# Hi/lo split of the S5 output moved from ScalarE to VectorE, with the first GLU weight split hoisted and the first GLU trip peeled

A Trainium2 kernel in raw Bass, reviewed for correctness before it was run.

## The reference

~~~python
import math
import jax, jax.numpy as jnp
from jax import lax
import numpy as np
D_MODEL = 1024
BATCH = 1
SEQ = 1024
DEPTH = 1
DEC_BATCH = 1
DEC_SEQ = 512
PAST_LEN = 128
D_S5 = D_MODEL // 2
S5_GROUP = 16
S5_GROUPS = D_S5 // S5_GROUP
S5_STATE = 64
N_DIR = 2
D_CONV = D_MODEL // 2
CONV_WIDTH = 3
N_MEM = 256
XATTN_HEADS = 4
XATTN_HEAD_DIM = D_MODEL // XATTN_HEADS
D_FF = -(-8 * D_MODEL // (3 * 256)) * 256
N_GATES = 2
D_IN = D_S5 + 3 * D_CONV + N_GATES * D_MODEL
EPS = 1e-6
DT_MIN = 1e-3
DT_MAX = 1e-1
kernel_name = "hybrid_s5_shortconv_memxattn_encoder"
def rmsnorm(x, g):
    xf = x.astype(jnp.float32)
    r = lax.rsqrt(jnp.mean(xf * xf, axis=-1, keepdims=True) + EPS)
    return (xf * r * g.astype(jnp.float32)).astype(x.dtype)
def s5_combine(e1, e2):
    a1, b1 = e1
    a2, b2 = e2
    return a1 * a2, a2 * b1 + b2
def s5_direction(u, a_re, a_im, log_dt, b_re, b_im, c_re, c_im, reverse):
    f32 = jnp.float32
    A = lax.complex(a_re.astype(f32), a_im.astype(f32))
    dt = jnp.exp(log_dt.astype(f32))[:, None]
    A_bar = jnp.exp(A * dt)
    Bm = lax.complex(b_re.astype(f32), b_im.astype(f32))
    B_bar = ((A_bar - 1.0) / A)[..., None] * Bm
    Cm = lax.complex(c_re.astype(f32), c_im.astype(f32))
    bu = jnp.einsum("gnp,blgp->blgn", B_bar, u.astype(jnp.complex64))
    a = jnp.broadcast_to(A_bar, bu.shape)
    _, h = lax.associative_scan(s5_combine, (a, bu), reverse=reverse, axis=1)
    return jnp.einsum("gpn,blgn->blgp", Cm, h).real
def hybrid_mixer(xn, w_in, b_gate, s5_a_re, s5_a_im, s5_log_dt, s5_b_re, s5_b_im,
                 s5_c_re, s5_c_im, s5_d, w_glu_a, w_glu_b, conv_w, w_conv_out, w_o):
    f32 = jnp.float32
    bsz, L, _ = xn.shape
    proj = jnp.einsum("bld,de->ble", xn, w_in)
    u_s5, x_c, gate_b, gate_c, g = jnp.split(
        proj, [D_S5, D_S5 + D_CONV, D_S5 + 2 * D_CONV, D_S5 + 3 * D_CONV], axis=-1)
    gates = jax.nn.sigmoid((g + b_gate).astype(f32))
    u = u_s5.astype(f32).reshape(bsz, L, S5_GROUPS, S5_GROUP)
    y = (s5_direction(u, s5_a_re[0], s5_a_im[0], s5_log_dt[0], s5_b_re[0], s5_b_im[0],
                      s5_c_re[0], s5_c_im[0], reverse=False)
         + s5_direction(u, s5_a_re[1], s5_a_im[1], s5_log_dt[1], s5_b_re[1], s5_b_im[1],
                        s5_c_re[1], s5_c_im[1], reverse=True))
    y = y.reshape(bsz, L, D_S5) + s5_d.astype(f32) * u_s5.astype(f32)
    y = jax.nn.gelu(y).astype(xn.dtype)
    s5_out = (y @ w_glu_a) * jax.nn.sigmoid(y @ w_glu_b)
    z = gate_c * x_c
    zp = jnp.pad(z, ((0, 0), (1, 1), (0, 0)))
    zc = conv_w[0] * zp[:, :-2] + conv_w[1] * zp[:, 1:-1] + conv_w[2] * zp[:, 2:]
    conv_out = (gate_b * zc) @ w_conv_out
    merged = gates[..., :D_MODEL] * s5_out.astype(f32) + gates[..., D_MODEL:] * conv_out.astype(f32)
    return merged.astype(xn.dtype) @ w_o
def memory_cross_attention(hn, mem, norm_mem_g, w_q, w_kv, w_xo):
    bsz, L, _ = hn.shape
    mn = rmsnorm(mem, norm_mem_g)
    q = (hn @ w_q).reshape(bsz, L, XATTN_HEADS, XATTN_HEAD_DIM)
    k, v = jnp.split(mn @ w_kv, 2, axis=-1)
    k = k.reshape(bsz, N_MEM, XATTN_HEADS, XATTN_HEAD_DIM)
    v = v.reshape(bsz, N_MEM, XATTN_HEADS, XATTN_HEAD_DIM)
    s = jnp.einsum("blhd,bmhd->bhlm", q, k).astype(jnp.float32) * (XATTN_HEAD_DIM ** -0.5)
    p = jax.nn.softmax(s, axis=-1).astype(v.dtype)
    o = jnp.einsum("bhlm,bmhd->blhd", p, v).reshape(bsz, L, D_MODEL)
    return o @ w_xo
def swiglu(hn, w_gate_up, w_down):
    gate, up = jnp.split(hn @ w_gate_up, 2, axis=-1)
    return (jax.nn.silu(gate) * up) @ w_down
def trunk(x, mem, norm_mix_g, w_in, b_gate, s5_a_re, s5_a_im, s5_log_dt, s5_b_re, s5_b_im,
          s5_c_re, s5_c_im, s5_d, w_glu_a, w_glu_b, conv_w, w_conv_out, w_o,
          norm_xattn_g, norm_mem_g, w_q, w_kv, w_xo, norm_ffn_g, w_gate_up, w_down,
          norm_final_g):
    h = x
    for l in range(DEPTH):
        xn = rmsnorm(h, norm_mix_g[l])
        h = h + hybrid_mixer(xn, w_in[l], b_gate[l], s5_a_re[l], s5_a_im[l], s5_log_dt[l],
                             s5_b_re[l], s5_b_im[l], s5_c_re[l], s5_c_im[l], s5_d[l],
                             w_glu_a[l], w_glu_b[l], conv_w[l], w_conv_out[l], w_o[l])
        hn = rmsnorm(h, norm_xattn_g[l])
        h = h + memory_cross_attention(hn, mem, norm_mem_g[l], w_q[l], w_kv[l], w_xo[l])
        hn = rmsnorm(h, norm_ffn_g[l])
        h = h + swiglu(hn, w_gate_up[l], w_down[l])
    return rmsnorm(h, norm_final_g)
def setup_inputs(seed: int = 0) -> dict:
    key = jax.random.key(seed)
    ks = jax.random.split(key, 32)
    f32 = jnp.float32
    nrm = lambda k, shape, scale: jax.random.normal(k, shape, f32) * scale
    gain = lambda k, shape: 1.0 + 0.02 * jax.random.normal(k, shape, f32)
    sd = (DEPTH, N_DIR, S5_GROUPS, S5_STATE)
    n_idx = jnp.arange(S5_STATE, dtype=f32)
    return {
        "x_prompt": nrm(ks[0], (BATCH, SEQ, D_MODEL), 1.0),
        "x_sample": nrm(ks[1], (DEC_BATCH, DEC_SEQ, D_MODEL), 1.0),
        "mem_prompt": nrm(ks[2], (BATCH, N_MEM, D_MODEL), 1.0),
        "mem_sample": nrm(ks[3], (DEC_BATCH, N_MEM, D_MODEL), 1.0),
        "norm_mix_g": gain(ks[4], (DEPTH, D_MODEL)),
        "w_in": nrm(ks[5], (DEPTH, D_MODEL, D_IN), D_MODEL ** -0.5),
        "b_gate": nrm(ks[6], (DEPTH, N_GATES * D_MODEL), 0.01),
        "s5_a_re": -0.5 + 0.01 * jax.random.normal(ks[7], sd, f32),
        "s5_a_im": math.pi * n_idx + 0.01 * jax.random.normal(ks[8], sd, f32),
        "s5_log_dt": jax.random.uniform(ks[9], (DEPTH, N_DIR, S5_GROUPS), f32,
                                        math.log(DT_MIN), math.log(DT_MAX)),
        "s5_b_re": nrm(ks[10], sd + (S5_GROUP,), (2 * S5_GROUP) ** -0.5),
        "s5_b_im": nrm(ks[11], sd + (S5_GROUP,), (2 * S5_GROUP) ** -0.5),
        "s5_c_re": nrm(ks[12], (DEPTH, N_DIR, S5_GROUPS, S5_GROUP, S5_STATE), (2 * S5_STATE) ** -0.5),
        "s5_c_im": nrm(ks[13], (DEPTH, N_DIR, S5_GROUPS, S5_GROUP, S5_STATE), (2 * S5_STATE) ** -0.5),
        "s5_d": nrm(ks[14], (DEPTH, D_S5), 1.0),
        "w_glu_a": nrm(ks[15], (DEPTH, D_S5, D_MODEL), D_S5 ** -0.5),
        "w_glu_b": nrm(ks[16], (DEPTH, D_S5, D_MODEL), D_S5 ** -0.5),
        "conv_w": nrm(ks[17], (DEPTH, CONV_WIDTH, D_CONV), CONV_WIDTH ** -0.5),
        "w_conv_out": nrm(ks[18], (DEPTH, D_CONV, D_MODEL), D_CONV ** -0.5),
        "w_o": nrm(ks[19], (DEPTH, D_MODEL, D_MODEL), D_MODEL ** -0.5),
        "norm_xattn_g": gain(ks[20], (DEPTH, D_MODEL)),
        "norm_mem_g": gain(ks[21], (DEPTH, D_MODEL)),
        "w_q": nrm(ks[22], (DEPTH, D_MODEL, D_MODEL), D_MODEL ** -0.5),
        "w_kv": nrm(ks[23], (DEPTH, D_MODEL, 2 * D_MODEL), D_MODEL ** -0.5),
        "w_xo": nrm(ks[24], (DEPTH, D_MODEL, D_MODEL), D_MODEL ** -0.5),
        "norm_ffn_g": gain(ks[25], (DEPTH, D_MODEL)),
        "w_gate_up": nrm(ks[26], (DEPTH, D_MODEL, 2 * D_FF), D_MODEL ** -0.5),
        "w_down": nrm(ks[27], (DEPTH, D_FF, D_MODEL), D_FF ** -0.5),
        "norm_final_g": gain(ks[28], (D_MODEL,)),
    }
def reference(x_prompt, x_sample, mem_prompt, mem_sample, norm_mix_g, w_in, b_gate,
              s5_a_re, s5_a_im, s5_log_dt, s5_b_re, s5_b_im, s5_c_re, s5_c_im, s5_d,
              w_glu_a, w_glu_b, conv_w, w_conv_out, w_o, norm_xattn_g, norm_mem_g,
              w_q, w_kv, w_xo, norm_ffn_g, w_gate_up, w_down, norm_final_g):
    weights = (norm_mix_g, w_in, b_gate, s5_a_re, s5_a_im, s5_log_dt, s5_b_re, s5_b_im,
               s5_c_re, s5_c_im, s5_d, w_glu_a, w_glu_b, conv_w, w_conv_out, w_o,
               norm_xattn_g, norm_mem_g, w_q, w_kv, w_xo, norm_ffn_g, w_gate_up, w_down,
               norm_final_g)
    y_prompt = trunk(x_prompt, mem_prompt, *weights)
    y_sample = trunk(x_sample, mem_sample, *weights)
    return (y_prompt, y_sample)
_drawn_inputs = setup_inputs
def setup_inputs(seed=0):
    import zlib
    import numpy as np
    out = dict(_drawn_inputs(seed))
    spreads = {}
    factors = {'norm_mix_g': 3.078,
     'b_gate': 8.0,
     's5_a_re': 64.0,
     's5_a_im': 28.424,
     's5_log_dt': 28.944,
     's5_b_re': 39.84,
     's5_b_im': 39.76,
     's5_c_re': 39.848,
     's5_c_im': 39.696,
     'norm_xattn_g': 8.0,
     'norm_mem_g': 8.0,
     'norm_ffn_g': 15.174,
     'norm_final_g': 7.449}
    for name, (base, spread) in spreads.items():
        noise = np.random.default_rng([zlib.crc32(name.encode()), seed]).standard_normal(out[name].shape)
        drawn = base * np.exp(spread * noise) if base else spread * noise
        out[name] = __import__('jax').numpy.asarray(drawn.astype(out[name].dtype))
    for name, factor in factors.items():
        out[name] = (out[name] * factor).astype(out[name].dtype)
    return out
~~~

## The kernel before

This version passed the check below.

Parts that the change does not touch are left out, as marked.

~~~python
import math
import concourse.bass as bass
from concourse import mybir
F32 = mybir.dt.float32
F32R = mybir.dt.float32r
I32 = mybir.dt.int32
ALU = mybir.AluOpType
ACT = mybir.ActivationFunctionType
AX = mybir.AxisListType
P = 128
D = 1024
KT = D // P
T_PROMPT, T_SAMPLE = 1024, 512
T = T_PROMPT + T_SAMPLE
BLK = 512
NB = T // BLK
NMEM = 256
M2 = 2 * NMEM
HEADS, HD = 4, 256
DH = 512
HT = DH // P
DFF = 2816
FT = DFF // P
EPS = 1e-6
SCALE = HD ** -0.5
GROUPS, GP, NS = 32, 16, 64
GD = 2 * GROUPS
C = 8
NC = T // C
SEG = T_SAMPLE // C
PAIRS = NC // 2
SEG_POS = (0, 2, 1)
LAGS = 2 * C - 1
NPOW = C + 1
SLOTW = 1024
RING = 6
STAGES = [("kv", 16, 1), ("u", 4, 3), ("conv", 12, 3), ("co", 4, 6), ("gate", 16, 3), ("glu", 8, 6),
          ("wo", 8, 3), ("q", 8, 3), ("xo", 16, 2)]
SLOT0, RES0 = {}, {}
_n = _q = 0
for _name, _slots, _per in STAGES:
    SLOT0[_name], RES0[_name] = _n, _q
    _n += _slots
    _q += _slots * _per
SLOT0["ffn"], RES0["ffn"] = _n, _q
CHUNKS = FT // 2
GRP, HB = T // 2, T // 4
RINGF, RAWS = 6, 3
G_STEPS = FT
G_ENTRIES, G_RAWS = 7 * FT + 4 * CHUNKS, 6 * CHUNKS
PAIR0 = 14
SIDE = 2
END_C, END_W = (0, 448), (448, 320)
END_RING = ((4, 5, 0, 1), (2, 3, 6, 7))
D_END, N_END = 2 * CHUNKS - 2, 2 * G_ENTRIES - 8
LAST_ROUND = [NB * h + b for h in range(HEADS) for b in (NB - 2, NB - 1)]
STAGE0 = SIDE
FFN_W = SLOT0["xo"] + KT
XO_SLOTS = 2 * KT
Y_SPLITS = (GROUPS // 4, 3 * GROUPS // 8, GROUPS // 2 - 1)
B11, T2, B21, T3, T1, T4, B22 = range(7)
STAGED = (T1, B11, T3, B22, T2, B21, T4)
OPIECES = (((0, 0, BLK, 0),), ((0, BLK, GRP, 0), (1, 0, 2 * BLK - GRP, GRP - BLK)), ((1, 2 * BLK - GRP, GRP, 0),))
PRODUCTS = ((0, B11), (1, T2), (0, B21), (1, T3), (2, T1), (3, T4), (2, B22))
LOG2E = 1.4426950408889634
LN2_HI, LN2_LO = 0.693359375, -2.12194440e-4
QUAD = 4
S5B_KB = (None, 24, 54, 60, 66, 72, 78, 30)
WROW = 20 * GP
ROW = (NPOW + C) * GP
SCAN_STEPS = T_PROMPT // C - 1
ROUND = 12582912.0
TWO_PI = (6.28125, 0.0019350051879882812, 3.0199159819185e-07)
class Count:
    def __init__(self, sem):
        self.sem, self.n, self.raised = sem, 0, 0
    def up(self, ins, k=1):
        ins.then_inc(self.sem, k)
        self.n = self.n + k
        self.raised += k
        return self.n
    def enter(self, i, each):
        self.base, self.each, self.raised = self.n, each, 0
        self.n = self.base + i * each
    def leave(self, times):
        assert self.raised == self.each, (self.raised, self.each)
        self.n = self.base + times * self.each
def build(nc, io, scratch):
    base = 2048
    assert nc.sbuf_base <= base
# ... lines 91 to 95 left out
    XN = keep("XN", [2, KT, T], F32R)
    WR = keep("WR", [2, SLOTW])
    WHI = keep("WHI", [2, SLOTW], F32R)
    WLO = keep("WLO", [2, SLOTW], F32R)
    RB = keep("RB", [T])
# ... lines 101 to 105 left out
    LR = keep("LR", [GD])
    LI = keep("LI", [GD])
    s5d = keep("s5d", [GROUPS])
    w0 = -(-off[0] // 2048) * 2048
    under = [-(-nc.sbuf_base // 64) * 64]
# ... lines 111 to 120 left out
    K = 1024
    def at(name, kb, shape, dt=F32):
        assert w0 + kb * K + 4 * math.prod(shape) <= nc.sbuf_usable_end, name
        return nc.alloc_sbuf_tensor_at(name, [P] + shape, dt, offset=w0 + int(kb * K))
    MN = at("MN", 0, [2, KT, M2], F32R)
    MEM = at("MEM", 32, [KT, M2])
    XS = [at(f"XS{n}", kb, [T]) for n, kb in enumerate((48, 54, 36, 42))]
    SQ = at("SQ", 60, [2, T])
    ACC = at("ACC", 72, [T])
    MACC = at("MACC", 78, [M2])
    MSQ = at("MSQ", 80, [2, M2])
    KVS = at("KVS", 32, [2, M2])
    VVH, VVL = at("VVH", 78, [4, M2], F32R), at("VVL", 48, [4, M2], F32R)
    RM = at("RM", 84, [M2])
    NT0 = at("NT0", 86, [BLK])
    PA = at("PA", 88, [16, GD])
    BX, BY, CX, CY, BBX, BBY = (at(n, 36 + 2 * i, [GROUPS, GP]) for i, n in
                                enumerate(("BX", "BY", "CX", "CY", "BBX", "BBY")))
    PVR, PVI, PWR, PWI = (at(n, 64.5 + 2.25 * i, [NPOW, GD]) for i, n in
                          enumerate(("PVR", "PVI", "PWR", "PWI")))
    PR, PI = at("PR", 76, [NPOW, GD]), at("PI", 78.25, [NPOW, GD])
    TB = at("TB", 76, [2, 4, ROW])
    TX = at("TX", 85, [4 * NPOW * GP])
    UB = at("UB", 48, [2, C, NC])
    CIN = at("CIN", 0, [HT, 2, T], F32R)
    XC = at("XC", 48, [T + 1])
    Z = at("Z", 54.25, [T + 3])
    TT = at("TT", 60.5, [2, BLK])
    COS = at("COS", 73, [2, T])
    H = at("H", 0, [PAIRS, GD, 2])
    U = at("U", 49, [GROUPS, NC])
    VT = at("VT", 73, [2, 4 * P])
    LL = at("LL", 79, [2, 2, LAGS * GP])
    VN = at("VN", 85, [2, 4, P])
    WK = at("WK", 89, [2, 4, P])
    BBL = at("BBL", 93, [2, 4, GP])
    S1, S2 = at("S1", 91, [2, GD]), at("S2", 92, [2, GD])
    TG = at("TG", 73, [2, BLK])
    GS = at("GS", 77, [T])
    WO, ML = [at("WO0", 83, [QUAD, 2, P])], [at(f"ML{q}", 87 + 2 * q, [QUAD, P]) for q in range(2)]
    YHL = at("YHL", 0, [2, HT, T], F32R)
    YH1 = at("YH1", 73, [2, T], F32R)
    G1L, G2L = at("G1L", 48, [2, T]), at("G2L", 60, [2, T])
    COL = [at(f"COL{n}", kb, [T]) for n, kb in enumerate((0, 24))]
    SB = at("SB", 85, [T])
    HR = at("HR", 0, [KT, T])
    SQ2 = at("SQ2", 48, [2, T])
    ACC2 = at("ACC2", 82, [T])
    NT = at("NT", 88, [BLK])
    QS = at("QS", 66, [2, T])
    XR = at("XR", 66, [2, T])
    KL = at("KL", 48, [2, 2, M2])
    VU = at("VU", 56, [2, 2, 2, 2, P], F32R)
    PB = at("PB", 64, [2, 4, NMEM])
    PT = at("PT", 72, [2, 2, BLK], F32R)
    QL = at("QL", 80, [2, 2, BLK])
    def low(name, kb, shape, dt=F32):
        return nc.alloc_sbuf_tensor_at(name, [P] + shape, dt, offset=base + int(kb * K))
    YL = low("YL", 0, [HT, C, NC])
    WO += [low(f"WO{q}", S5B_KB[q], [QUAD, 2, P]) for q in range(1, GROUPS // QUAD)]
    ML += [low(f"ML{q}", S5B_KB[q] + 4, [QUAD, P]) for q in range(2, GROUPS // QUAD)]
    XH = [low(f"XH{n}", 12 * n, [HT, HB], F32R) for n in range(7)]
    XL = [low(f"XL{n}", 12 * n + 6, [HT, HB], F32R) for n in range(7)]
    XF = [low(f"XF{n}", 12 * n + 6, [HT, HB]) for n in range(7)]
    AF = low("AF", 84, [2, 2, GRP], F32R)
    AF2 = at("AF2", 81, [2, 2, GRP], F32R)
    RINGS = (96, 104, 112, 100, 108, 116)
    EH = [low(f"EH{n}", kb, [BLK], F32R) for n, kb in enumerate(RINGS)]
    EL = [low(f"EL{n}", kb + 2, [BLK], F32R) for n, kb in enumerate(RINGS)]
    SW = [at(f"SW{n}", 48 + 2 * n, [BLK]) for n in range(4)]
    UP1, UP2 = at("UP1", 56, [HB]), at("UP2", 57.5, [HB])
    RAW = [at(f"RAW{n}", 60 + 4 * n, [SLOTW]) for n in range(RAWS)]
    RAWX = at("RAWX", 88.5, [SLOTW])
    S1T, U2T, U3T, G2T, SG1, SG2 = (at(n, 72 + 1.5 * i, [HB]) for i, n in
                                    enumerate(("S1T", "U2T", "U3T", "G2T", "SG1", "SG2")))
    FA, FS = at("FA", 82, [GRP]), at("FS", 85, [GRP])
    EH += [low(f"EH{RINGF + n}", 28 + 4 * n, [BLK], F32R) for n in range(2)]
    EL += [low(f"EL{RINGF + n}", 30 + 4 * n, [BLK], F32R) for n in range(2)]
    FSQ = [low(f"FSQ{b}", 14 * b, [KT, END_W[b]]) for b in range(2)]
    FACC = [low(f"FACC{b}", 24 + 2 * b, [END_W[b]]) for b in range(2)]
    ON = [low(f"ON{g}", 48 * g, [2, KT, GRP], F32R) for g in range(2)]
    SQX = at("SQX", 72, [2, GRP])
    XT1, XT4, XB22 = (at(n, 75 + 6 * i, [HT, HB]) for i, n in enumerate(("XT1", "XT4", "XB22")))
    SF = [at(f"SF{n}", 81 + 1.5 * n, [HB]) for n in range(5)]
    SL = [at(f"SL{n}", 81 + 1.5 * n, [HB], F32R) for n in range(5)]
    SH = [at(f"SH{n}", 88.5 + 1.5 * n, [HB], F32R) for n in range(3)]
    XD = nc.dram_tensor("scratch_XD", (7, 2, P, HT, HB), F32).ap()
    U_d, CO_d, G_d, BB_d, L_d, M_d, Y_d, KV_d, Q_d = (
        scratch[k] for k in ("U", "CO", "G", "BB", "L", "M", "Y", "KV", "Q"))
    W_d = nc.dram_tensor("scratch_VW", (P, GROUPS, 2 * (ROW + GP)), F32).ap()
    K_d = KV_d[0:KT]
    VV_d = [v.rearrange("e p (m d) -> e p m d", d=P) for v in
            (KV_d[KT:2 * KT], nc.dram_tensor("scratch_VR", (KT, P, M2), F32).ap())]
    X_SLOT = {3: 0, 4: 1, 5: 2, 7: 3, 8: 4, 9: 5, 10: 6, 11: 7}
    PS = [nc.alloc_psum_tensor(f"bank{i}", [P, BLK], F32) for i in range(8)]
    sem = {}
    def S(name):
        if name not in sem:
            sem[name] = nc.alloc_semaphore(name)
# ... lines 220 to 224 left out
    res, evac = S("results"), S("evacuated")
    def loop(eng, times):
        return eng.Fori(0, times)
    block = nc.Block()
# ... lines 229 to 243 left out
    def states_from(cols):
        return (cols[:, :, ::2], cols.rearrange("p g (k c) -> p g k c", k=3)[:, :, :, 1:SEG - 1:2],
                cols[:, :, SEG - 1:SEG])
    def y_part(low, k):
        return YHL[:, low, k] if k > 1 else YH1[:, low] if k else XN[:, low, KT - 1]
    def y_block(a, b):
# ... lines 250 to 281 left out
    def _(sp):
# ... lines 283 to 402 left out
        def gate(i, par):
# ... lines 404 to 410 left out
            sp.wait_ge(S("gate_made"), 2 * NB * i + NB * (par + 1))
            sp.dma_start(tile_of(G_d, 2 * i + par), GS[:]).then_inc(S("gate_stored"), 16)
        with loop(nc.sync, 7) as i:
            for par in range(2):
# ... lines 415 to 418 left out
        def load_y(q):
            k, half = q // 2, q % 2
            sp.wait_ge(S(f"y_stored{q % 4}"), 16 * (q // 4 + 1))
            for g in range(4 * half, 4 * half + 4):
                sp.dma_start(YL[GP * g:GP * (g + 1), k], y_rows[8 * k + g]).then_inc(S(f"y_in{k}"), 16)
        for q in range(GROUPS // QUAD):
            load_y(q)
        def glu_loads(j):
# ... lines 427 to 429 left out
            for dst, src in ((COL[b][:], CO_d[j]), (G2L[:, b], G_d[KT + j]), (G1L[:, b], G_d[j])):
                sp.dma_start(dst, src).then_inc(S(f"glu_in{b}"), 16)
        sp.wait_ge(S("gate_stored"), 16 * 2 * KT)
        glu_loads(0)
        for j in range(KT):
# ... lines 435 to 548 left out
    def _(pool):
        step = Count(S("pool_step"))
        def then(ins):
            step.up(ins)
            pool.wait_ge(step.sem, step.n)
        def tt(out, a, b, op):
            then(nc.gpsimd.tensor_tensor(out, a, b, op))
# ... lines 556 to 562 left out
        AR, AI, CR, CI, CIS = (PA[:, j, :] for j in (3, 4, 5, 6, 7))
# ... lines 564 to 644 left out
    def _(pe):
# ... lines 646 to 704 left out
        def first_half_pair(name, ready, ins):
# ... lines 706 to 708 left out
            for k in range(HT):
                if k < HT - 1:
                    pe.wait_ge(*ready(k, NB - 1 if name == "co" else 0))
                for n in range(2 * NB):
                    if k == HT - 1 and n < NB:
                        pe.wait_ge(*ready(k, n))
                    if k == 0 and name == "glu" and n == 4:
                        pe.wait_ge(S("y_made"), GROUPS // 2)
                    last = product(bank(q + n)[:], wts(0, n // NB * HT + k), ins(k, n % NB), k == 0, k == HT - 1)
                    if k == HT - 1:
# ... lines 719 to 833 left out
        for k in range(KT):
            for b in range(NB):
                if k == 0:
                    pe.wait_ge(evac, RES0["glu"] - NB + b - RING + 1)
                last = product(bank(RES0["glu"] - NB + b)[:], wts(1, k), xin(k, b), k == 0, k == KT - 1)
                if k == KT - 1:
# ... lines 840 to 843 left out
        for q in range(GROUPS // QUAD):
            pe.wait_ge(s5b_in(q), 96 if q > 1 else 48)
            for g in range(QUAD):
                it = 2 * q + g // 2
                if g % 2 == 0 and it == 2:
                    pe.wait_ge(evac, RES0["glu"])
                if g % 2 == 0 and it >= 4:
                    pe.wait_ge(S("y_made"), it - 3)
# ... lines 852 to 857 left out
                if g % 2:
                    last.then_inc(S("s5_out"), 1)
        yin = lambda k, b: (y_part(0, k)[:, blk(b)], y_part(1, k)[:, blk(b)])
        pe.wait_ge(S("y_made"), GROUPS // 2 - 2)
        first_half_pair("glu", lambda k, b: (S("y_lo"), k + 1 + b), yin)
        slots("glu", 4, K4, yin, first=1)
# ... lines 864 to 1067 left out
    def _(act):
        def copy(out, in_, scale=1.0):
            return nc.scalar.activation(out, in_, ACT.Copy, scale=scale)
        def hi(m, q, i=0, each=0, di=1):
            par = m % 2
            act.wait_ge(raw[par], 16 * (m // 2 + 1) + 16 * di * i)
            act.wait_ge(res, q + each * i)
            copy(WHI[:, par, :], WR[:, par, :]).then_inc(whi, 1)
        def apart():
            act.wait_ge(whi, 1)
# ... lines 1078 to 1087 left out
        def x_tile(k):
            act.wait_ge(S(f"tile_in{k % 4}"), 16 * (k // 4 + 1 + k % 4 // 2))
            copy(XN[:, 0, k, :], XS[k % 4][:], gains[:, 0, k:k + 1]).then_inc(S("x_hi"), 1)
            if k >= 2:
                act.wait_ge(S("x_acc"), k - 1)
            nc.scalar.activation(SQ[:, k % 2, :], XS[k % 4][:], ACT.Square).then_inc(S("x_sq"), 1)
        act.dma_start(gains[:], io["gains"]).then_inc(S("gains_in"), 16)
        act.wait_ge(raw[0], 16)
        copy(WHI[:, 0, :], WR[:, 0, :]).then_inc(whi, 1)
        act.wait_ge(S("gains_in"), 16)
        for k in range(KT):
            if k % 2 == 0:
                act.wait_ge(mem_in(k // 2), 16)
            copy(MN[:, 0, k, :], MEM[:, k, :], gains[:, 1, k:k + 1]).then_inc(S("mem_hi"), 1)
        act.wait_ge(raw[1], 16)
        copy(WHI[:, 1, :], WR[:, 1, :]).then_inc(whi, 1)
        for k in range(4):
            mem_square(k)
        hi(2, 1)
        for k in range(4, KT):
            mem_square(k)
        hi(3, 2)
        act.wait_ge(S("consts_in"), 7 * 16)
        act.wait_ge(S("mem_sums"), 1)
# ... lines 1112 to 1114 left out
        def values_hi(half):
# ... lines 1116 to 1118 left out
            for m in range(M2 // P):
                n = KT + 4 * half + m
                if half:
                    act.wait_ge(S(f"kv_stored{n % 2}"), 16 * (KT // 2 + 4))
                copy(VVH[:, m, :], PS[4 * half + m][:], rcol[:, m:m + 1]).then_inc(S("mem_hi"), 1)
        for n in range(3, 2 * KT):
            if n == KT + 4:
                values_hi(0)
            hi(n + 1, n)
            if n in X_SLOT:
                x_tile(X_SLOT[n])
# ... lines 1130 to 1137 left out
        values_hi(1)
        def hi_pair(name, i, each, par):
            hi(SLOT0[name] + par + 1, RES0[name] + each * par, i, 2 * each)
        for j in range(4):
            hi(SLOT0["u"] + j + 1, RES0["u"] + NB * j)
        with loop(nc.scalar, 2) as i:
            for par in range(2):
                act.wait_ge(S(f"kv_stored{par}"), 192 * i)
            for jj in range(2):
                j = 2 * i + jj
                for part in range(3):
                    m = 3 * jj + part
                    hi(SLOT0["conv"] + m + 1, RES0["conv"] + NB * m, i, 6 * NB, 3)
                    if part == 1:
                        act.wait_ge(S("z"), NB * (jj + 1) + 2 * NB * i)
                        apart()
                        copy(XC[:], Z[:, 1:T + 2], convw[:, bass.ds(j, 1), 1:2].rearrange("p o a -> p (o a)")
                             ).then_inc(S("tap1"), 1)
                    if part == 2:
                        if jj == 1:
                            act.wait_ge(S("tables_made"), 32 * i)
                        for b in range(NB):
                            n = NB * jj + b
                            act.wait_ge(S("cin"), n + 1 + 2 * NB * i)
                            apart()
                            copy(one(CIN, j)[:, 0, blk(b)], TT[:, n % 2, :]).then_inc(S("cin_hi"), 1)
        with loop(nc.scalar, 2) as i:
            for par in range(2):
                hi_pair("co", i, 6, par)
        def states_away(it, src):
            cols = src[:, 0:2 * NC].rearrange("p (g c) -> p g c", g=2)
            for to, out in zip(states_to(2 * it), states_from(cols)):
                copy(to, out).then_inc(S("h_fwd"), 1)
        def s5a(i):
            for par in range(2):
                it = 2 * i + par
                act.wait_ge(S("v_turned"), it + 1)
                if not isinstance(i, int):
                    act.wait_ge(S("states_bwd"), it - 1)
                copy(VT[:, par, :], PS[par][:]).then_inc(S("v_staged"), 1)
                act.wait_ge(S("states_fwd"), it + 1)
                apart()
                states_away(it, PS[2 + par])
        act.wait_ge(S("mix_stored0"), 96)
        s5a(0)
        with nc.scalar.Fori(1, 8) as i:
            s5a(i)
        def gate(i):
            for par in range(2):
                hi_pair("gate", i, NB, par)
                act.wait_ge(S("gate_stored"), 32 * i + 16 * par)
                copy(bcol[:, par:par + 1], bgate[:, bass.ds(2 * i + par, 1)]).then_inc(S("bias"), 1)
                act.wait_ge(S("bias"), 2 * i + par + 1)
                for b in range(NB):
                    n = NB * par + b
                    act.wait_ge(evac, RES0["gate"] + n + 1 + 2 * NB * i)
                    nc.scalar.activation(GS[:, blk(b)], TG[:, n % 2, :], ACT.Sigmoid, bias=bcol[:, par:par + 1]
                                         ).then_inc(S("gate_made"), 1)
        for par in range(2):
            act.wait_ge(S(f"lags_stored{par}"), 128)
        with loop(nc.scalar, 8) as i:
            gate(i)
        def y_split(k):
            act.wait_ge(S(f"y_in{k}"), 128)
            if k == 1:
                act.wait_ge(S("gate_stored"), 16 * 2 * KT)
            copy(y_part(0, k).rearrange("p (c t) -> p c t", t=C), YL[:, k].rearrange("p t c -> p c t")
                 ).then_inc(S("y_hi"), 1)
        for it in range(GROUPS // 2):
            act.wait_ge(S("s5_out"), it + 1)
            made = PS[4 + (it + 2) % 4][:, 0:2 * NC].rearrange("p (g k c) -> p g k c", g=2, k=3)
            y = U[:, 2 * it:2 * it + 2, :].rearrange("p g (k c) -> p g k c", k=3)
            nc.scalar.activation(y[:, :, 0], made[:, :, 0], ACT.Gelu_apprx_tanh)
            nc.scalar.activation(y[:, :, 1:][:, :, ::-1], made[:, :, 1:], ACT.Gelu_apprx_tanh).then_inc(S("y_made"), 1)
            if it % 2:
                act.wait_ge(S("y_made"), it + 1)
                g = slice(QUAD * (it // 2), QUAD * (it // 2 + 1))
                act.dma_start(Y_d[:, g, :], U[:, g, :]).then_inc(S(f"y_stored{it // 2 % 4}"), 16)
            if it in Y_SPLITS:
                y_split(Y_SPLITS.index(it))
        act.wait_ge(S(f"y_in{HT - 1}"), 128)
        for b in range(NB):
            copy(y_block(y_part(0, HT - 1), b), yl_block(b)).then_inc(S("y_hi"), 1)
        def glu(i):
            for par in range(2):
                j = 2 * i + par
                hi_pair("glu", i, 6, par)
                for b in range(NB):
                    act.wait_ge(evac, RES0["glu"] + 6 * par + b + 1 + 12 * i)
                    nc.scalar.activation(SB[:, blk(b)], SB[:, blk(b)], ACT.Sigmoid).then_inc(S("glu_gate"), 1)
                if isinstance(i, int) and par:
                    act.wait_ge(res, RES0["glu"] + 6 * KT)
                for b in range(NB):
                    act.wait_ge(S("merged"), NB * par + b + 1 + 2 * NB * i)
                    apart()
                    copy(one(XN[:, 0], j)[:, blk(b)], SB[:, blk(b)]).then_inc(S("merged_hi"), 1)
        with loop(nc.scalar, 3) as i:
            glu(i)
        glu(3)
        def residual(name, norm):
            def pair(i):
                for par in range(2):
                    j = 2 * i + par
                    hi_pair(name, i, NB, par)
                    act.wait_ge(evac, RES0[name] + NB * (par + 1) + 2 * NB * i)
                    if not isinstance(i, int):
                        act.wait_ge(S("squares_added"), KT * (norm - 1) + j - 1)
                        apart()
                    nc.scalar.activation(SQ2[:, par, :], one(HR, j), ACT.Square).then_inc(S("squares"), 1)
            pair(0)
            with nc.scalar.Fori(1, 3) as i:
                pair(i)
            hi_pair(name, 3, NB, 0)
            square(norm, KT - 2, RES0[name] + NB * (KT - 1), SQ2[:, 0, :])
            if norm == 1:
                hi_pair(name, 3, NB, 1)
        def square(norm, k, made, out):
            act.wait_ge(evac, made)
            if k >= 2:
                act.wait_ge(S("squares_added"), KT * (norm - 1) + k - 1)
            nc.scalar.activation(out, HR[:, k, :], ACT.Square).then_inc(S("squares"), 1)
        def split_residual(name, norm):
            gain = gains[:, norm + 1, :]
            for k in range(KT):
                if k < KT - 1:
                    act.wait_ge(S("xn_free"), (KT - 1) * (norm - 1) + k + 2)
                else:
                    act.wait_ge(res, RES0[name] + NB * KT)
                    act.wait_ge(evac, RES0[name] + NB * KT)
                copy(XN[:, 0, k, :], HR[:, k, :], gain[:, k:k + 1]).then_inc(S("hn_hi"), 1)
            square(norm, KT - 1, RES0[name] + NB * KT, SQ2[:, 1, :])
            nxt = "q" if norm == 1 else "ffn"
            hi(SLOT0[nxt] + 1, RES0[nxt])
            roots(norm)
        residual("wo", 1)
        split_residual("wo", 1)
        hi_pair("q", 0, NB, 1)
        with nc.scalar.Fori(1, 4) as i:
            for par in range(2):
                hi_pair("q", i, NB, par)
        nc.scalar.activation(rcol[:, 0:1], epsc[:], ACT.Exp)
        act.wait_ge(S("q_stored0"), 64)
# ... lines 1280 to 1289 left out
        for n in range(HEADS * NB):
            h, b = divmod(n, NB)
            if n == HEADS * NB - 2:
                hi(SLOT0["xo"] + 1, RES0["xo"])
            if n:
                act.wait_ge(S("att_out"), 2 * n)
            for m in range(2):
                act.wait_ge(S("p_turned"), 2 * n + m + 1)
                if n == m == 0:
                    act.wait_ge(S("q_stored1"), 64)
                copy(PT[:, 0, m, :], PS[4 + m][:]).then_inc(S("pt_hi"), 1)
            if n + 2 < HEADS * NB:
                softmax(n + 2)
            for e in range(2):
                act.wait_ge(S("att_out"), 2 * n + e + 1)
                for g, c0, c1, s0 in OPIECES[b]:
                    last = copy(ON[g][:, 0, 2 * h + e, c0:c1], PS[6 + e][:, s0:s0 + c1 - c0])
                last.then_inc(S("o_hi"), 1)
        def entry_hi(n, p, src):
            copy(EH[p][:], src).then_inc(S("entry_hi"), 1)
        def next_hi(kind, n, p, s, rg, ru, i):
            if kind in (0, 2):
# ... lines 1312 to 1320 left out
        def act_hi(s, kk, b):
            act.wait_ge(S("acts"), 2 * s + b + 1)
            copy(acts_of(s)[:, 0, kk, acol(b)], (UP1, UP2)[b][:]).then_inc(S("act_hi"), 1)
        def ffn_step(n, p, s, odd, rg, ru, follow, rd, ng, nu, i, fresh=False, side=None, roots=None, close=False):
            for j in range(7):
# ... lines 1326 to 1330 left out
                if j == 0:
                    if not (isinstance(s, int) and s == 0):
                        act.wait_ge(S("summed"), 5 * s - 3)
                    copy(S1T[:], PS[0][:, 0:HB]).then_inc(S("first_kept"), 1)
                if j == 2:
                    if s == 0:
# ... lines 1337 to 1370 left out
        def staged_hi(a, m, f, made):
# ... lines 1372 to 1374 left out
            elif a:
                act.wait_ge(S(f"staged_out{m % 3}"), staged_count(a - 1, (6, 4, 5)[m]))
            copy(SH[m % 3][:], SF[f][:]).then_inc(S("staged_hi"), 1)
        def stage_hi(a, slot):
            if slot == 2:
# ... lines 1380 to 1390 left out
        def x_hi(j):
            act.wait_ge(S("x_made"), (1, 6, 7, 5, 3, 8, 4)[j])
            copy(XH[j][:], (XF[0], XF[1], XF[2], XF[3], XT1, XT4, XB22)[j][:]).then_inc(S("x_high"), 1)
        def side_square(g, k):
            if g and k == 0:
# ... lines 1396 to 1481 left out
    def _(dve):
        step = Count(S("vector_step"))
        def then(ins):
            step.up(ins)
            dve.wait_ge(step.sem, step.n)
        V = nc.vector
        def tt(out, a, b, op):
            then(V.tensor_tensor(out, a, b, op))
        def ts(out, a, s1, s2, op0, op1=None):
            then(V.tensor_scalar(out, a, s1, s2, op0, op1) if op1 is not None
                 else V.tensor_scalar(out, a, s1, None, op0))
        def lo(m, di_i=0):
            par = m % 2
            dve.wait_ge(whi, m + 1 + di_i)
# ... lines 1496 to 1663 left out
        for col in (0, T_PROMPT + 1, T + 2):
            step.up(V.memset(Z[:, col:col + 1], 0.0))
        dve.wait_ge(step.sem, step.n)
        with loop(V, 2) as i:
            step.enter(i, 2)
            for jj in range(2):
# ... lines 1670 to 1673 left out
                for b in range(NB):
                    V.tensor_tensor(XC[:, zcols(b)], take(q + b, i, each), RB[:, blk(b)], ALU.mult
                                    ).then_inc(evac, 1)
                lo(SLOT0["conv"] + 3 * jj + 2, 6 * i)
                for b in range(NB):
                    V.tensor_tensor(TT[:, b % 2, :], take(q + 3 + b, i, each), RB[:, blk(b)], ALU.mult
# ... lines 1680 to 1683 left out
                dve.wait_ge(S("z"), NB * (jj + 1) + 2 * NB * i)
                lo(SLOT0["conv"] + 3 * jj + 3, 6 * i)
                dve.wait_ge(S("tap1"), jj + 1 + 2 * i)
                tap = convw[:, bass.ds(j, 1), :].rearrange("p o a -> p (o a)")
# ... lines 1688 to 1710 left out
                cin_lo(NB - 1)
            step.leave(2)
        def conv_out(i):
            for par in range(2):
                lo(SLOT0["co"] + par + 1, 2 * i)
                for e in range(2):
                    dve.wait_ge(S(f"mix_stored{e}"), 32 + 32 * i + 16 * par)
# ... lines 1718 to 1721 left out
        for par in range(2):
            dve.wait_ge(S(f"tables_stored{par}"), 2 * 4 * 16)
        with loop(V, 2) as i:
            conv_out(i)
        for slot in (0, SEG):
# ... lines 1727 to 1729 left out
        def s5a(i):
            for par in range(2):
# ... lines 1732 to 1744 left out
                src = PS[4 + par][:, 0:2 * NC].rearrange("p (g c) -> p g c", g=2)
                for to, out in zip(states_to(GROUPS + 2 * it), states_from(src[:, :, ::-1])):
                    V.tensor_copy(to, out).then_inc(S("h_bwd"), 1)
        with loop(V, 8) as i:
            step.enter(i, 4)
            s5a(i)
            step.leave(8)
        dve.wait_ge(S("h_fwd"), 48)
        dve.wait_ge(S("h_bwd"), 48)
        scan = Count(S("scan"))
        def advance(pair, step, both, nxt_step=None):
            def seqs(s, p0=0, p1=P):
                a = H[p0:p1, bass.ds(pair + s // 2, SEG // 2 + 1 if both else 1), :, s % 2]
# ... lines 1758 to 1761 left out
            half = P // 2
            nxt = seqs(step + 1 if nxt_step is None else nxt_step)
            scan.up(V.tensor_tensor(S1[:, 0:n, :], seqs(step), wide(LR), ALU.mult))
            real = scan.n
            scan.up(V.tensor_tensor(S2[0:half, 0:n, :], seqs(step, half, P), wide(LI, half, P), ALU.mult))
            scan.up(V.tensor_tensor(S2[half:P, 0:n, :], seqs(step, 0, half), wide(LI, 0, half), ALU.mult))
            dve.wait_ge(scan.sem, real)
            scan.up(V.tensor_tensor(nxt, nxt, S1[:, 0:n, :], ALU.add))
            dve.wait_ge(scan.sem, scan.n)
            scan.up(V.tensor_tensor(nxt, nxt, S2[:, 0:n, :], ALU.add))
            dve.wait_ge(scan.sem, scan.n)
        def gates(i, both, pair, steps):
            for par in range(2):
                lo(SLOT0["gate"] + par + 1, 2 * i)
                for b in range(NB):
                    n = NB * par + b
                    src = take(RES0["gate"] + n, i, 2 * NB)
                    if both != "first" or n >= 2:
                        dve.wait_ge(S("gate_made"), n - 1 + 2 * NB * i)
                    V.tensor_tensor(TG[:, n % 2, :], src, RB[:, blk(b)], ALU.mult).then_inc(evac, 1)
                for s in range(steps[par]):
                    advance(pair, steps[0] * par + s, both is not False)
        gates(0, "first", 0, (8, 8))
        with V.Fori(1, 3) as i:
            scan.enter(i - 1, 80)
            gates(i, True, 8 * i, (8, 8))
            scan.leave(2)
        gates(3, True, 24, (8, 7))
        advance(0, SEG - 1, False, 2 * SEG)
        with V.Fori(4, 7) as i:
            scan.enter(i - 4, 90)
            gates(i, False, 9 * i + 28, (9, 9))
            scan.leave(3)
        gates(7, False, 91, (9, 0))
        assert scan.n == 5 * SCAN_STEPS
        for k in range(HT - 1):
            dve.wait_ge(S("y_hi"), k + 1)
            V.tensor_tensor(y_part(1, k).rearrange("p (c t) -> p c t", t=C),
                            YL[:, k].rearrange("p t c -> p c t"),
                            y_part(0, k).rearrange("p (c t) -> p c t", t=C).bitcast(F32), ALU.subtract
                            ).then_inc(S("y_lo"), 1)
        for b in range(NB):
            dve.wait_ge(S("y_hi"), HT + b)
            V.tensor_tensor(y_block(y_part(1, HT - 1), b), yl_block(b),
                            y_block(y_part(0, HT - 1), b).bitcast(F32), ALU.subtract).then_inc(S("y_lo"), 1)
        def glu(i):
            for par in range(2):
                j = 2 * i + par
                q = RES0["glu"] + 6 * par
                lo(SLOT0["glu"] + par + 1, 2 * i)
                dve.wait_ge(S("merged_lo"), NB * par + 2 * NB * i)
                for b in range(NB):
                    V.tensor_copy(SB[:, blk(b)], take(q + b, i, 12)).then_inc(evac, 1)
                def merged_lo(b):
                    n = NB * par + b
                    dve.wait_ge(S("merged_hi"), n + 1 + 2 * NB * i)
                    rest(one(XN[:, 1], j)[:, blk(b)], SB[:, blk(b)], one(XN[:, 0], j)[:, blk(b)]
                         ).then_inc(S("merged_lo"), 1)
                for b in range(NB):
                    n = NB * par + b
                    src = take(q + NB + b, i, 12)
                    dve.wait_ge(S("glu_gate"), n + 1 + 2 * NB * i)
                    V.tensor_tensor(SB[:, blk(b)], src, SB[:, blk(b)], ALU.mult).then_inc(evac, 1)
                    dve.wait_ge(evac, q + NB + b + 1 + 12 * i)
                    dve.wait_ge(S(f"glu_in{par}"), 48 * (i + 1))
                    tt(SB[:, blk(b)], SB[:, blk(b)], G1L[:, par, blk(b)], ALU.mult)
                    dve.wait_ge(S("gated_conv"), j + 1)
                    V.tensor_tensor(SB[:, blk(b)], SB[:, blk(b)], G2L[:, par, blk(b)], ALU.add
                                    ).then_inc(S("merged"), 1)
                    if b:
                        merged_lo(b - 1)
                merged_lo(NB - 1)
        with loop(V, 3) as i:
            step.enter(i, 2 * NB)
            glu(i)
            step.leave(3)
        glu(3)
        def add_squares(norm, k, sq):
            dve.wait_ge(S("squares"), KT * (norm - 1) + k + 1)
            dve.wait_ge(S("squares_added"), KT * (norm - 1) + k)
            V.tensor_tensor(ACC2[:], ACC2[:], sq, ALU.add).then_inc(S("squares_added"), 1)
        def residual(name, norm, first):
            def pair(i):
                for par in range(2):
                    j = 2 * i + par
                    lo(SLOT0[name] + par + 1, 2 * i)
                    if first:
                        dve.wait_ge(S(f"xr_in{par}"), 16 * (i + 1))
                    for b in range(NB):
                        src = take(RES0[name] + NB * par + b, i, 2 * NB)
                        h = one(HR, j)[:, blk(b)]
                        V.tensor_tensor(h, src, XR[:, par, blk(b)] if first else h, ALU.add).then_inc(evac, 1)
                    if par or not isinstance(i, int):
                        add_squares(norm, j - 1, SQ2[:, 1 - par, :])
            then(V.memset(ACC2[:], 0.0))
            pair(0)
            with V.Fori(1, 3) as i:
                pair(i)
            def last(j):
                for b in range(NB):
                    src = take(RES0[name] + NB * j + b)
                    if first and b == 0:
                        dve.wait_ge(S(f"xr_in{j % 2}"), 16 * (j // 2 + 1))
                    h = HR[:, j, blk(b)]
                    V.tensor_tensor(h, src, XR[:, j % 2, blk(b)] if first else h, ALU.add).then_inc(evac, 1)
            def split(k):
                dve.wait_ge(S("hn_hi"), KT * (norm - 1) + k + 1)
                V.scalar_tensor_tensor(out=XN[:, 1, k, :], in0=HR[:, k, :], scalar=gains[:, norm + 1, k:k + 1],
                                       in1=XN[:, 0, k, :].bitcast(F32), op0=ALU.mult, op1=ALU.subtract
                                       ).then_inc(S("hn_lo"), 1)
            lo(SLOT0[name] + KT - 1)
            last(KT - 2)
            add_squares(norm, KT - 3, SQ2[:, 1, :])
            lo(SLOT0[name] + KT)
            split(0)
            add_squares(norm, KT - 2, SQ2[:, 0, :])
# ... lines 1878 to 1880 left out
            split(KT - 1)
            lo(SLOT0["q" if norm == 1 else "ffn"] + 1)
            add_squares(norm, KT - 1, SQ2[:, 1, :])
            reciprocals(norm)
# ... lines 1885 to 1891 left out
        queries(0, 0)
        lo(SLOT0["q"] + 2)
        queries(0, 1)
        with V.Fori(1, 4) as i:
            for par in range(2):
                lo(SLOT0["q"] + par + 1, 2 * i)
                queries(i, par)
        def maxima(n):
# ... lines 1900 to 1915 left out
        for n in range(HEADS * NB):
# ... lines 1917 to 1934 left out
            if n == HEADS * NB - 3:
                lo(SLOT0["xo"] + 1)
        def entry_lo(n, p, src):
            dve.wait_ge(S("entry_hi"), n + 1)
# ... lines 1939 to 2257 left out
def kernel(**inputs):
# ... lines 2259 to 2308 left out
    for name, v in arrays.items():
        arrays[name] = np.ascontiguousarray(v)
        io[name] = nc.dram_tensor(name, v.shape, F32, kind="ExternalInput").ap()
    io["yT"] = nc.dram_tensor("yT", (KT, P, T), F32, kind="ExternalOutput").ap()
# ... lines 2313 to 2315 left out
    scratch = {k: nc.dram_tensor(f"scratch_{k}", s, F32).ap() for k, s in shapes.items()}
# ... lines 2317 to 2321 left out
~~~

## The change

The S5 output loop on ScalarE should run its GELUs and stores back to back, without stopping to round the first three row tiles of y. VectorE, free once the scan ends, now rounds tiles 0 to 2 itself and forms their low parts. The split of GLU weight slot 1 moves ahead of this phase on both engines so that it is off the critical path. `glu(0)` is peeled from the loops to leave that split out.

~~~diff
--- before.py
+++ after.py
@@ -56,9 +56,8 @@
 LAST_ROUND = [NB * h + b for h in range(HEADS) for b in (NB - 2, NB - 1)]
 STAGE0 = SIDE
 FFN_W = SLOT0["xo"] + KT
 XO_SLOTS = 2 * KT
-Y_SPLITS = (GROUPS // 4, 3 * GROUPS // 8, GROUPS // 2 - 1)
 B11, T2, B21, T3, T1, T4, B22 = range(7)
 STAGED = (T1, B11, T3, B22, T2, B21, T4)
 OPIECES = (((0, 0, BLK, 0),), ((0, BLK, GRP, 0), (1, 0, 2 * BLK - GRP, GRP - BLK)), ((1, 2 * BLK - GRP, GRP, 0),))
 PRODUCTS = ((0, B11), (1, T2), (0, B21), (1, T3), (2, T1), (3, T4), (2, B22))
@@ -1196,14 +1195,9 @@
         for par in range(2):
             act.wait_ge(S(f"lags_stored{par}"), 128)
         with loop(nc.scalar, 8) as i:
             gate(i)
-        def y_split(k):
-            act.wait_ge(S(f"y_in{k}"), 128)
-            if k == 1:
-                act.wait_ge(S("gate_stored"), 16 * 2 * KT)
-            copy(y_part(0, k).rearrange("p (c t) -> p c t", t=C), YL[:, k].rearrange("p t c -> p c t")
-                 ).then_inc(S("y_hi"), 1)
+        hi(SLOT0["glu"] + 1, RES0["glu"])
         for it in range(GROUPS // 2):
             act.wait_ge(S("s5_out"), it + 1)
             made = PS[4 + (it + 2) % 4][:, 0:2 * NC].rearrange("p (g k c) -> p g k c", g=2, k=3)
             y = U[:, 2 * it:2 * it + 2, :].rearrange("p g (k c) -> p g k c", k=3)
@@ -1212,27 +1206,27 @@
             if it % 2:
                 act.wait_ge(S("y_made"), it + 1)
                 g = slice(QUAD * (it // 2), QUAD * (it // 2 + 1))
                 act.dma_start(Y_d[:, g, :], U[:, g, :]).then_inc(S(f"y_stored{it // 2 % 4}"), 16)
-            if it in Y_SPLITS:
-                y_split(Y_SPLITS.index(it))
         act.wait_ge(S(f"y_in{HT - 1}"), 128)
         for b in range(NB):
             copy(y_block(y_part(0, HT - 1), b), yl_block(b)).then_inc(S("y_hi"), 1)
         def glu(i):
             for par in range(2):
                 j = 2 * i + par
-                hi_pair("glu", i, 6, par)
+                if not (isinstance(i, int) and i == par == 0):
+                    hi_pair("glu", i, 6, par)
                 for b in range(NB):
                     act.wait_ge(evac, RES0["glu"] + 6 * par + b + 1 + 12 * i)
                     nc.scalar.activation(SB[:, blk(b)], SB[:, blk(b)], ACT.Sigmoid).then_inc(S("glu_gate"), 1)
-                if isinstance(i, int) and par:
+                if isinstance(i, int) and i and par:
                     act.wait_ge(res, RES0["glu"] + 6 * KT)
                 for b in range(NB):
                     act.wait_ge(S("merged"), NB * par + b + 1 + 2 * NB * i)
                     apart()
                     copy(one(XN[:, 0], j)[:, blk(b)], SB[:, blk(b)]).then_inc(S("merged_hi"), 1)
-        with loop(nc.scalar, 3) as i:
+        glu(0)
+        with nc.scalar.Fori(1, 3) as i:
             glu(i)
         glu(3)
         def residual(name, norm):
             def pair(i):
@@ -1793,23 +1787,32 @@
             gates(i, False, 9 * i + 28, (9, 9))
             scan.leave(3)
         gates(7, False, 91, (9, 0))
         assert scan.n == 5 * SCAN_STEPS
+        lo(SLOT0["glu"] + 1)
         for k in range(HT - 1):
-            dve.wait_ge(S("y_hi"), k + 1)
+            dve.wait_ge(S(f"y_in{k}"), 128)
+            if k == 1:
+                dve.wait_ge(S("gate_stored"), 16 * 2 * KT)
+            if k == 2:
+                dve.wait_ge(S("s5_out"), GROUPS // 2)
+            V.tensor_copy(y_part(0, k).rearrange("p (c t) -> p c t", t=C), YL[:, k].rearrange("p t c -> p c t")
+                          ).then_inc(S("y_rounded"), 1)
+            dve.wait_ge(S("y_rounded"), k + 1)
             V.tensor_tensor(y_part(1, k).rearrange("p (c t) -> p c t", t=C),
                             YL[:, k].rearrange("p t c -> p c t"),
                             y_part(0, k).rearrange("p (c t) -> p c t", t=C).bitcast(F32), ALU.subtract
                             ).then_inc(S("y_lo"), 1)
         for b in range(NB):
-            dve.wait_ge(S("y_hi"), HT + b)
+            dve.wait_ge(S("y_hi"), b + 1)
             V.tensor_tensor(y_block(y_part(1, HT - 1), b), yl_block(b),
                             y_block(y_part(0, HT - 1), b).bitcast(F32), ALU.subtract).then_inc(S("y_lo"), 1)
         def glu(i):
             for par in range(2):
                 j = 2 * i + par
                 q = RES0["glu"] + 6 * par
-                lo(SLOT0["glu"] + par + 1, 2 * i)
+                if not (isinstance(i, int) and i == par == 0):
+                    lo(SLOT0["glu"] + par + 1, 2 * i)
                 dve.wait_ge(S("merged_lo"), NB * par + 2 * NB * i)
                 for b in range(NB):
                     V.tensor_copy(SB[:, blk(b)], take(q + b, i, 12)).then_inc(evac, 1)
                 def merged_lo(b):
@@ -1830,12 +1833,13 @@
                                     ).then_inc(S("merged"), 1)
                     if b:
                         merged_lo(b - 1)
                 merged_lo(NB - 1)
-        with loop(V, 3) as i:
-            step.enter(i, 2 * NB)
+        glu(0)
+        with V.Fori(1, 3) as i:
+            step.enter(i - 1, 2 * NB)
             glu(i)
-            step.leave(3)
+            step.leave(2)
         glu(3)
         def add_squares(norm, k, sq):
             dve.wait_ge(S("squares"), KT * (norm - 1) + k + 1)
             dve.wait_ge(S("squares_added"), KT * (norm - 1) + k)
~~~

## The check

The check is the build for the chip, then a run in the instruction-level simulator with its race detector on. The run must end, and the outputs must be finite and agree with the reference within bounds. The ways it can end:

A. it passes
B. a data race: two accesses to the same memory (SBUF, PSUM or DRAM) that nothing orders, a PSUM bank conflict among them
C. a semaphore race: a wait that different increments can meet, or an increment or clear that is not ordered with a wait and can change what the wait sees
D. deadlock or hang: instructions wait on each other for ever, whether the build finds the cycle, the simulator stops, or the run times out
E. NaN or inf turns up in an output or on the way
F. wrong values: finite, but they differ from the reference by more than the check allows
G. a read of memory that was never written or still holds another tile's data, or an access out of bounds
H. the build refuses the kernel: no space, an operand or instruction that the hardware rules do not allow, or a check of the builder such as low-precision accumulation
I. the chip stops the program with an error

## The review, before the run

**Least trusted: the `y_stored` semaphores.** ScalarE issues one store per quad: `act.dma_start(Y_d[:, g, :], U[:, g, :]).then_inc(S(f"y_stored{it // 2 % 4}"), 16)`. There are eight stores on four semaphores:
- Quads 0 and 4 share `y_stored0` (it=1 and it=9).
- Quads 1 and 5 share `y_stored1` (it=3 and it=11).
- Quads 2 and 6 share `y_stored2` (it=5 and it=13).
- Quads 3 and 7 share `y_stored3` (it=7 and it=15).

SP waits with `sp.wait_ge(S(f"y_stored{q % 4}"), 16 * (q // 4 + 1))`, so 16 must mean the first store and 32 both.

Before the change, ScalarE itself closed this. `Y_SPLITS` is (8, 12, 15).
- At it=8, `y_split(0)` waited `y_in0 >= 128`. That needs `load_y(0)` and `load_y(1)`, so SP had passed its waits on `y_stored0` and `y_stored1` before the stores at it=9 and it=11.
- At it=12, `y_split(1)` waited `y_in1 >= 128`, which covers `y_stored2` and `y_stored3` before it=13 and it=15.

After the change those waits sit on VectorE, and nothing carries them back to ScalarE inside the loop. At it=9 ScalarE has waited only on `s5_out` and its own `y_made`. In the PE lines shown, the s5b loop waits on `s5b_in`, `evac` and `y_made`, and none of these follows SP's `load_y`.

Quad 4's store can therefore be in flight while SP still stands at `y_stored0 >= 16`. Its increments and quad 0's can both meet that wait. The Trainium skill's page on DMA descriptors warns of this case: a DMA's 16 arrives in parts from several engines, so two DMAs in flight on one semaphore can fill a count before the first has landed. SP could then read `Y_d` rows of quad 0 too early. In practice quad 0 probably finishes long before, so values would be right, but no ordering proves it.

**Checked and found safe**
- `y_rounded`: three increments, waits 1, 2, 3, before each subtract reads the rounded tile.
- `y_hi`: now only NB increments, with waits `b + 1`. `y_lo` still reaches 6, matching PE's `k + 1 + b`.
- XN[:, 0, 7] for tile 0: PE's gate reads finish before VectorE's last `take` of a gate result.
- YH1 (73–85 KB) overlaps TG, GS and WO0 (83–87). `gate_stored >= 256` covers TG and GS. `y_in1` implies `s5_out >= 8`, so quad 0's WO0 reads are done.
- YHL tile 2 lies over H. `dve.wait_ge(S("s5_out"), GROUPS // 2)` covers all s5b reads.
- YL tiles are reused by merged XN columns only after `merged`, which follows VectorE's reads.
- Hoisted `hi(SLOT0["glu"] + 1, RES0["glu"])`: same slot and result count as `hi_pair("glu", 0, 6, 0)`. The last gate has already been evacuated, so the `res` wait is met. `lo` follows through `whi`.
- The hoist needs SP to fetch that slot before `load_y`. The fetch lines are not shown; a two-slot-ahead refill would do it in the last gate trip. This is a small deadlock risk.
- Peeling: `glu(0)` adds 6 steps, then `enter(i - 1, 6)` and `leave(2)` give 18, as before. The added `and i` keeps the final `res` wait out of trip 0.
- A constant wait for 0 already occurs in `add_squares(1, 0, ...)`.
- Shapes of `tensor_copy` match the old ScalarE copy, and VectorE already writes float32r. Rounding should agree.
- PSUM use is unchanged.

Chances: A 12%, B 5%, C 73%, D 6%, E 0.5%, F 1.5%, G 0.5%, H 1%, I 0.5%.

Forecast: C.

## The result

The version failed with a semaphore race.

~~~text
SemaphoreRace: Activation (I-13684) increments semaphore 145:y_stored0 from 16 to 32 and is not ordered after SP (I-623)'s wait for it >= 16, which can be met by Activation (I-13652) (incremented it to 16) and also by this update: on hardware the wait may pass after either.
~~~

## The repair

A later version passed the same check. Against the failing version:

~~~diff
--- before.py
+++ after.py
@@ -1200,18 +1200,20 @@
         for it in range(GROUPS // 2):
             act.wait_ge(S("s5_out"), it + 1)
             made = PS[4 + (it + 2) % 4][:, 0:2 * NC].rearrange("p (g k c) -> p g k c", g=2, k=3)
             y = U[:, 2 * it:2 * it + 2, :].rearrange("p g (k c) -> p g k c", k=3)
             nc.scalar.activation(y[:, :, 0], made[:, :, 0], ACT.Gelu_apprx_tanh)
             nc.scalar.activation(y[:, :, 1:][:, :, ::-1], made[:, :, 1:], ACT.Gelu_apprx_tanh).then_inc(S("y_made"), 1)
             if it % 2:
                 act.wait_ge(S("y_made"), it + 1)
                 g = slice(QUAD * (it // 2), QUAD * (it // 2 + 1))
+                if it // 2 >= 4:
+                    act.wait_ge(S(f"y_in{it // 4 - 2}"), 128)
                 act.dma_start(Y_d[:, g, :], U[:, g, :]).then_inc(S(f"y_stored{it // 2 % 4}"), 16)
         act.wait_ge(S(f"y_in{HT - 1}"), 128)
         for b in range(NB):
             copy(y_block(y_part(0, HT - 1), b), yl_block(b)).then_inc(S("y_hi"), 1)
         def glu(i):
             for par in range(2):
                 j = 2 * i + par
                 if not (isinstance(i, int) and i == par == 0):
                     hi_pair("glu", i, 6, par)
~~~

## Why

**The fault.** ScalarE stores y one quad at a time, eight stores onto four semaphores: `act.dma_start(Y_d[:, g, :], U[:, g, :]).then_inc(S(f"y_stored{it // 2 % 4}"), 16)`. Stores happen only at odd `it`, and the loop is plain Python. `y_stored0` is therefore raised exactly twice by this line: at it=1 (quad 0, 0 to 16) and at it=9 (quad 4, 16 to 32).

SP waits with `sp.wait_ge(S(f"y_stored{q % 4}"), 16 * (q // 4 + 1))`. For q=0 this is a wait for 16, which must mean that quad 0 has landed. That holds if quad 4's store cannot be in flight while SP is still at that wait.

Before the change the order came from `y_split`, in ScalarE's own stream. `Y_SPLITS` is (8, 12, 15).
- At it=8, `act.wait_ge(S(f"y_in{k}"), 128)` held ScalarE on `y_in0`. Each `load_y` issues four loads of 16, and two calls feed each `y_in{k}`, so 128 needs `load_y(0)` and `load_y(1)` in full. SP had then passed its waits for 16 on `y_stored0` and `y_stored1`. The stores at it=9 and it=11 come later in the stream.
- At it=12, the same wait on `y_in1` covered `y_stored2` and `y_stored3` before it=13 and it=15.

The change moved the rounding of tiles 0 to 2 to VectorE, and these waits went with it: `dve.wait_ge(S(f"y_in{k}"), 128)`. VectorE then raises `y_rounded`, which it waits on itself, and `y_lo`, which PE reads only after its S5 output loop. No shown path leads from SP's `load_y` back to ScalarE inside the loop. ScalarE's remaining wait, on `y_in{HT - 1}`, follows all eight stores.

The tool reports this: the increment of `y_stored0` from 16 to 32 "is not ordered after SP (I-623)'s wait for it >= 16". By the count above, that increment belongs to the store at it=9 and the wait to `load_y(0)`. The other three semaphores lost their order in the same way, though the message names only the first.

**The repair.** Before quads 4 to 7, ScalarE now runs `act.wait_ge(S(f"y_in{it // 4 - 2}"), 128)`. The index is 0 at it=9 and it=11, and 1 at it=13 and it=15. Those are the same two facts that `y_split` used to supply, at nearly the same places. The waits at it=11 and it=15 add nothing beyond those at it=9 and it=13.

This is a cure, not a way of silencing the check. Quad 4's store is issued only after loads that SP issues behind its wait for 16, so no other increment can meet that wait. It adds no cycle that the printed lines show: in `load_y` the loads of quads 0 to 3 wait on stores made earlier in ScalarE's stream, and the later version ran to its end. `y_in0` and `y_in1` each total 128, so the new waits have no such ambiguity.

**Not involved.** The hoisted `hi` and `lo` of the GLU slot, the peeled `glu(0)`, the `y_rounded` chain and the renumbered `y_hi` waits are untouched by the repair, and the later version passed with them.

**Not settled.** The runs do not show whether the failing version's values would have been right, nor whether the other three semaphores would have been reported in turn.

## On a chip

It could do harm: the Trainium skill's page on DMA bandwidth and descriptors says that a completion count arrives in parts from several engines, and that two DMAs in flight on one semaphore can let a wait pass before the first has landed, with stale data seen on trn2. SP could then load rows of quad 0 from `Y_d` too early. In the code the two stores lie eight loop trips apart, so a wrong result would probably be rare; no chip run is shown.

## The review in hindsight

The review named the cause and chose the right letter. The deciding step was to list which quads share each `y_stored` semaphore, and then to ask what had kept the second store behind SP's first wait. It found the answer in lines the change deletes: `y_split(0)` at it=8 and `y_split(1)` at it=12, each holding ScalarE on `y_in` just ahead of the stores that reuse a semaphore. It then looked for a replacement path through `s5_out`, `y_made` and PE's waits, and found none.

Its prediction matches the message to the semaphore and the values: quad 4's store at it=9 against SP's wait for 16 on `y_stored0`.

Its small deadlock worry over the hoisted GLU split did not come true: the repaired version keeps the hoist and passed. The review had marked that point as resting on fetch lines that are left out. No real flaw stands out.

## What to carry to other kernels

When work moves from one engine to another, list every wait that leaves the first engine's stream with it, and ask what else that wait was ordering. A wait that guards a buffer may also be the only thing that keeps a reused DMA semaphore unambiguous. For each semaphore shared by several DMAs, show that no wait for an earlier value can also be met by the later DMA's increment: for example, issue the later DMA only after every wait for the earlier value has passed, or give each transfer in flight its own semaphore. If the work goes but the order is still needed, keep the bare wait.
